# A change to a kernel

A Trainium2 kernel in raw Bass. Each change is traced through the code before it is run; then its result is given, and at the end why.

## The inputs

From the reference program:

~~~python
D_MODEL = 1024
BATCH = 1
SEQ = 1024
DEPTH = 2
DEC_BATCH = 8
DEC_SEQ = 16
PAST_LEN = 512
CHUNK = 64
N_MIXERS = 2
N_A = (DEPTH + 1) // 2
N_B = DEPTH // 2
A_HEADS = 16
A_KV_HEADS = 4
A_HEAD_DIM = D_MODEL // A_HEADS
A_GROUP = A_HEADS // A_KV_HEADS
IDX_HEADS = 8
IDX_DIM = 64
TOPK_MAX = 256
Q_BLOCK = 128
A_SPLITS = [A_HEADS * A_HEAD_DIM, A_KV_HEADS * A_HEAD_DIM, A_KV_HEADS * A_HEAD_DIM,
            IDX_HEADS * IDX_DIM, IDX_DIM, IDX_HEADS]
A_IN = sum(A_SPLITS)
GLA_HEADS = 4
GLA_DK = D_MODEL // 2 // GLA_HEADS
GLA_DV = D_MODEL // GLA_HEADS
GLA_RANK = 16
GLA_TAU = 16.0
GLA_CHUNK = 64
B_SPLITS = [GLA_HEADS * GLA_DK, GLA_HEADS * GLA_DK, GLA_HEADS * GLA_DV, D_MODEL, GLA_RANK]
B_IN = sum(B_SPLITS)
D_FF = 4 * D_MODEL
EPS = 1e-6
kernel_name = 'dsa_gla_streaming_encoder_step'
_drawn_inputs = setup_inputs
def setup_inputs(seed: int = 0) -> dict:
    key = jax.random.key(seed)
    ks = jax.random.split(key, 20)
    f32 = jnp.float32
    nrm = lambda k, shp, s: jax.random.normal(k, shp, f32) * s
    return {
        'x_prompt': nrm(ks[0], (BATCH, SEQ, D_MODEL), 1.0),
        'x_sample': nrm(ks[1], (DEC_BATCH, DEC_SEQ, D_MODEL), 1.0),
        'cache_k': nrm(ks[2], (N_A, DEC_BATCH, PAST_LEN, A_KV_HEADS, A_HEAD_DIM), 1.0),
        'cache_v': nrm(ks[3], (N_A, DEC_BATCH, PAST_LEN, A_KV_HEADS, A_HEAD_DIM), 1.0),
        'cache_kidx': nrm(ks[4], (N_A, DEC_BATCH, PAST_LEN, IDX_DIM), 1.0),
        'state_gla': nrm(ks[5], (N_B, DEC_BATCH, GLA_HEADS, GLA_DK, GLA_DV), 1.0),
        'norm_mix': 1.0 + nrm(ks[6], (DEPTH, D_MODEL), 0.01),
        'norm_ffn': 1.0 + nrm(ks[7], (DEPTH, D_MODEL), 0.01),
        'norm_final': 1.0 + nrm(ks[8], (D_MODEL,), 0.01),
        'a_w_in': nrm(ks[9], (N_A, D_MODEL, A_IN), D_MODEL ** -0.5),
        'a_w_o': nrm(ks[10], (N_A, A_HEADS * A_HEAD_DIM, D_MODEL), (A_HEADS * A_HEAD_DIM) ** -0.5),
        'b_w_in': nrm(ks[11], (N_B, D_MODEL, B_IN), D_MODEL ** -0.5),
        'b_w_a2': nrm(ks[12], (N_B, GLA_RANK, GLA_HEADS * GLA_DK), GLA_RANK ** -0.5),
        'b_b_a': nrm(ks[13], (N_B, GLA_HEADS * GLA_DK), 0.1),
        'b_norm': 1.0 + nrm(ks[14], (N_B, GLA_DV), 0.01),
        'b_w_o': nrm(ks[15], (N_B, GLA_HEADS * GLA_DV, D_MODEL), (GLA_HEADS * GLA_DV) ** -0.5),
        'ffn_w_up': nrm(ks[16], (DEPTH, D_MODEL, D_FF), D_MODEL ** -0.5),
        'ffn_w_down': nrm(ks[17], (DEPTH, D_FF, D_MODEL), D_FF ** -0.5),
    }
def setup_inputs(seed=0):
    import zlib
    import numpy as np
    out = dict(_drawn_inputs(seed))
    spreads = {}
    factors = {}
    for name, (base, spread) in spreads.items():
        noise = np.random.default_rng([zlib.crc32(name.encode()), seed]).standard_normal(out[name].shape)
        drawn = base * np.exp(spread * noise) if base else spread * noise
        out[name] = __import__('jax').numpy.asarray(drawn.astype(out[name].dtype))
    for name, factor in factors.items():
        out[name] = (out[name] * factor).astype(out[name].dtype)
    return out
~~~

## The kernel

This version passes the check below. Parts that the changes do not touch are left out, as marked.

~~~python
from contextlib import ExitStack
import numpy as np
import concourse.bass as bass
from concourse import mybir
F32 = mybir.dt.float32
F32R = mybir.dt.float32r
U32 = mybir.dt.uint32
BF16 = mybir.dt.bfloat16
F16 = mybir.dt.float16
ACT = mybir.ActivationFunctionType
ALU = mybir.AluOpType
AX = mybir.AxisListType
P = 128
D = 1024
KB = D // P
# ... lines 16 to 18 left out
TOK = NT * P
GRP = 3
NG = NT // GRP
GW = GRP * P
# ... lines 23 to 27 left out
GH, DK, DV, RANK = 4, 128, 256, 16
# ... lines 29 to 31 left out
CW = 256
# ... lines 33 to 40 left out
class Block:
    ended = []
    def __init__(self, nc, name):
        self.nc, self.name, self.ctx, self.sems = nc, name, ExitStack(), []
# ... lines 45 to 54 left out
    def sb(self, name, shape, dt=F32):
        return self.ctx.enter_context(self.nc.sbuf_tensor(f"{self.name}_{name}", shape, dt))
    def ps(self, name, shape, dt=F32):
        return self.ctx.enter_context(self.nc.psum_tensor(f"{self.name}_{name}", shape, dt))
    def sem(self, name):
        self.sems.append(self.nc.alloc_semaphore(f"{self.name}_{name}"))
        return self.sems[-1]
class TwoSlots:
    def __init__(self, *slots):
        self.slots = slots
    def __getitem__(self, at):
        return self.slots[at[1]][(at[0],) + tuple(at[2:])]
class Shared:
    def __init__(self, nc, ctx, name, ident, weights=True, raw0=None):
        def sb(what, shape, dt=F32):
            return ctx.enter_context(nc.sbuf_tensor(f"{name}_{what}", shape, dt))
        self.ident, self.sb = ident, sb
        self.xhi, self.xlo = sb("xT_hi", [P, KB, TOK], F32R), sb("xT_lo", [P, KB, TOK], F32R)
        if raw0 is not None:
            self.raw0 = raw0
        if weights:
            self.add_weights(first_raw=raw0 is not None)
# ... lines 77 to 80 left out
        sb = self.sb
# ... lines 82 to 86 left out
            self.whi, self.wlo = (TwoSlots(z, sb(f"w_{what}1", [P, KB, CW], F32R)) for z, what in ((self.hi0, "hi"), (self.lo0, "lo")))
        else:
            self.whi, self.wlo = sb("w_hi", [P, 2, KB, CW], F32R), sb("w_lo", [P, 2, KB, CW], F32R)
class TokenStage:
    XS = 4
    def __init__(self, b, sh, tag="", src_dram=None, src_sb=None, ready=None, gamma=None, y=None, order=None, banks=None, there=(), last_stored=None, u=None, junk=None, g=None):
        self.b, self.sh, self.src_dram, self.src_sb, self.gamma, self.y = b, sh, src_dram, src_sb, gamma, y
        self.ready = ready
        self.normed = gamma is not None
        self.order = order if order is not None else range(NT)
        self.tile_in = [b.sem(f"{tag}tile_in{i}") for i in range(self.XS)]
        if src_dram is not None:
            self.x = TwoSlots(*there, *(b.sb(f"{tag}x_in{i}", [P, D]) for i in range(len(there), self.XS)))
        self.there, self.last_stored = len(there), last_stored
        if y is None:
            self.psT = banks if banks is not None else b.ps(tag + "psT", [P, 2, 512])
            self.ring = self.psT.shape[1]
        else:
            self.stored = [b.sem(tag + "y_stored0"), b.sem(tag + "y_stored1")]
        if self.normed:
            self.junk = junk if junk is not None else b.sb(tag + "sq_junk", [P, D])
            self.g = g if g is not None else b.sb(tag + "gamma", [P, D])
            self.ss, self.ms, self.rstd = b.sb(tag + "sumsq", [P, NT]), b.sb(tag + "meansq", [P, NT]), b.sb(tag + "rstd", [P, NT])
            self.mhalf = b.sb(tag + "mhalf", [P, 1])
            self.u = u if u is not None else b.sb(tag + "u", [P, 2, D])
            self.gamma_in, self.sumsq_ready = b.sem(tag + "gamma_in"), b.sem(tag + "sumsq_ready")
            self.mhalf_ready, self.ms_ready, self.rstd_ready = b.sem(tag + "mhalf_ready"), b.sem(tag + "ms_ready"), b.sem(tag + "rstd_ready")
            self.u_ready = b.sem(tag + "u_ready")
        self.t_done, self.hi_done, self.lo_done = b.sem(tag + "t_done"), b.sem(tag + "thi_done"), b.sem(tag + "tlo_done")
# ... lines 116 to 185 left out
    def pe_transpose(self, e, t):
# ... lines 187 to 190 left out
        src = self.u[:, t % 2, :] if self.normed else self.tile(t)
# ... lines 192 to 199 left out
    def sp_store(self, e, t):
        e.wait_ge(self.u_ready, t + 1)
        e.dma_start(self.y(t), self.u[:, t % 2, :]).then_inc(self.stored[t % 2], 16)
# ... lines 203 to 207 left out
TERMS = ((0, 0), (0, 1), (1, 0))
def low_half(e, lo, raw, hi, parts=4):
    n = lo.shape[1] // parts
    for i in range(parts):
        part = slice(n * i, n * (i + 1))
        last = e.tensor_tensor(lo[:, part], raw[:, part], hi[:, part], ALU.subtract)
    return last
def wide_of(z):
# ... lines 216 to 223 stand in the diff
        self.pre = pre
        if banks is None:
            self.acc = b.ps("acc", [P, self.NA, 512])
# ... lines 227 to 230 left out
            own = b.sb("stage", [P, NB - (last_slot is not None), width])
# ... lines 232 to 236 left out
        self.whi_done, self.wlo_done = b.sem("whi_done"), b.sem("wlo_done")
        self.first, self.loaded = not preset, loaded
# ... lines 239 to 241 left out
        self.unit_done, self.unit_out, self.next_done = b.sem("unit_done"), b.sem("unit_out"), b.sem("next_done")
# ... lines 243 to 245 left out
        self.stored = [last_slot[1] if i == self.late else b.sem(f"stored{i}") for i in range(NB)]
# ... lines 247 to 249 left out
            self.res = b.sb("residual", [P, NB, self.cw])
        self.units = units = []
        orders = orders or {}
        for ci, c in enumerate(chunks):
            M = c["w"].shape[1]
            if c["form"] == "T":
                us = [dict(c=ci, g=g, j=j, m=min(P, M - j), n=GW) for g in orders.get(ci, range(NG)) for j in range(0, M, P)]
            else:
# ... lines 258 to 265 stand in the diff
            u["sig_before"] = x
        self.of = [[u for u in units if u["c"] == ci] for ci in range(len(chunks))]
# ... lines 268 to 273 left out
            self.n_stores.append(n)
# ... lines 275 to 281 stand in the diff
        return ci
    def first_part(self, r):
        return (slice(None), self.slot(0), slice(KB // 2 * r, KB // 2 * (r + 1)), slice(0, self.width(0)))
# ... lines 285 to 290 left out
    def act_first_hi(self, act, parts=(0, 1)):
        for r in parts:
            if not self.loaded:
                act.wait_ge(self.w0_in[r], 16)
            act.activation(self.sh.whi[self.first_part(r)], self.sh.raw[self.first_part(r)], ACT.Copy).then_inc(self.w0hi_done, 1)
    def dve_first_lo(self, dve, parts=(0, 1)):
        for r in parts:
            dve.wait_ge(self.w0hi_done, r + 1)
# ... lines 299 to 317 stand in the diff
        if ci >= 2:
# ... lines 319 to 325 stand in the diff
        low_half(e, self.sh.wlo[:, self.slot(ci), :, 0:M], self.sh.raw[:, self.slot(ci), :, 0:M],
                 self.sh.whi[:, self.slot(ci), :, 0:M].bitcast(F32), parts).then_inc(self.wlo_done, 1)
    def sp_load_res(self, sp, u):
        if self.residual is not None:
            if u["i"] >= self.NB:
                sp.wait_ge(self.unit_out, u["i"] - self.NB + 1)
# ... lines 332 to 334 left out
    def sp_store(self, sp, u):
        if u["stores"]:
            sp.wait_ge(self.unit_out, u["i"] + 1)
        for dst, view in u["stores"]:
            sp.dma_start(dst, view(self.stage[:, u["i"] % self.NB, :])).then_inc(self.stored[u["i"] % self.NB], 16)
# ... lines 340 to 352 stand in the diff
                sp.wait_ge(self.stored[s], self.n_stores[s])
    def pe_unit(self, pe, u):
        i, NA = u["i"], self.NA
        if u is self.of[u["c"]][0] and u["c"] > 0:
            pe.wait_ge(self.wlo_done, self.splits(u["c"]))
        if i >= NA:
            pe.wait_ge(self.unit_out, i - NA + 1)
        s, last, n = self.slot(u["c"]), KB * len(TERMS) - 1, 0
        w, x = (self.sh.whi, self.sh.wlo), (self.sh.xhi, self.sh.xlo)
        for k in range(KB):
            if i == 0 and self.first and k % (KB // 2) == 0:
                pe.wait_ge(self.w0lo_done, k // (KB // 2) + 1)
            for a, c in TERMS:
                if u["form"] == "T":
                    mm = pe.matmul(self.acc[0:u["m"], i % NA, 0:GW], w[a][:, s, k, u["j"]:u["j"] + u["m"]],
                                   x[c][:, k, u["g"] * GW:(u["g"] + 1) * GW], start=(n == 0), stop=(n == last))
                else:
                    mm = pe.matmul(self.acc[:, i % NA, 0:u["n"]], x[c][:, k, u["t"] * P:(u["t"] + 1) * P],
# ... lines 371 to 391 stand in the diff
            pe.wait_ge(self.wlo_done, self.splits(len(self.chunks)))
        pe.wait_ge(self.unit_out, i - self.NA + 1)
        s, last, n = self.slot(len(self.chunks)), KB * len(TERMS) - 1, 0
        w, xT = (self.sh.whi, self.sh.wlo), (self.sh.xhi, self.sh.xlo)
# ... lines 396 to 417 left out
    def act_sigmoid(self, act, u):
        i, s = u["i"], u["i"] % self.NB
        act.wait_ge(self.unit_done, i + 1 - self.pre)
        if i >= self.NB:
            act.wait_ge(self.unit_out, i - self.NB + 1)
        act.activation(self.sig[:, s, 0:u["n"]], self.acc[:, i % self.NA, 0:u["n"]], ACT.Sigmoid).then_inc(self.sig_done, 1)
# ... lines 424 to 430 stand in the diff
            if self.residual is not None:
                dve.wait_ge(self.res_in[s], 16 * (i // self.NB + 1))
                dve.tensor_tensor(cols, src, self.res[:, s, 0:n], ALU.add).then_inc(self.unit_out, 1)
            else:
                dve.tensor_tensor(cols, src, cols, ALU.add).then_inc(self.unit_out, 1)
        elif u["op"] == "silu":
            dve.wait_ge(self.sig_done, u["sig_before"] + 1)
            dve.tensor_tensor(self.stage[rows, s, 0:n], src, self.sig[rows, s, 0:n], ALU.mult).then_inc(self.unit_out, 1)
        elif u["op"] == "copy":
            dve.tensor_copy(self.stage[rows, s, 0:n], src).then_inc(self.unit_out, 1)
        else:
            dve.tensor_scalar(self.stage[rows, s, 0:n], src, u["op"], None, ALU.mult).then_inc(self.unit_out, 1)
# ... lines 443 to 451 stand in the diff
        for n in runs:
            now, us = us[:n], us[n:]
            out += [(0, u) for u in now] + [(1, u) for u in now]
        assert not us
        return out
# ... lines 457 to 462 left out
    def missing(self, hi):
        return hi > self.halves or (hi == self.halves and self.next_w is None)
    def whole(self, z, hi):
        return z[:, self.slot(hi), :, :]
    def sp_load_w(self, sp, hi):
        if self.missing(hi):
# ... lines 469 to 476 stand in the diff
    def act_w_hi(self, act, hi):
        if self.missing(hi):
            return
        loads = self.loads_before(hi) + 1 - self.there * (hi % 2)
        if loads:
            act.wait_ge(self.w_in[hi % 2], 16 * loads)
        if hi >= 2 and hi % 2 == 0:
            act.wait_ge(self.first_done, hi // 2)
        elif hi >= 2:
            act.wait_ge(self.unit_done, self.of[hi // 2 - 1][-1]["i"] + 1)
        act.activation(self.whole(self.sh.whi, hi), self.whole(self.sh.raw, hi), ACT.Copy).then_inc(self.whi_done, 1)
# ... lines 488 to 494 stand in the diff
        if x == 0:
            pe.wait_ge(self.wlo_done, self.halves)
        pe.wait_ge(self.unit_out, max(u["i"] for u in self.units if u["i"] % self.NA == x) + 1)
        s, last, n = self.slot(self.halves), KB * len(TERMS) - 1, 0
        w, xT = (self.sh.whi, self.sh.wlo), (self.sh.xhi, self.sh.xlo)
# ... lines 500 to 504 left out
        mm.then_inc(self.next_done, 1)
# ... lines 506 to 513 stand in the diff
        n, last = 0, self.KH * len(TERMS) - 1
        for k in range(self.KH):
# ... lines 516 to 520 left out
                n += 1
        if r == 1:
# ... lines 523 to 528 stand in the diff
        G = len(groups)
        gm = Wide(b, sh, groups, not loaded, h=h, residual=residual, next_w=next_w, loaded=loaded, orders={0: order} if order else None,
                  banks=banks, begun=begun, there=int(src_dram is None))
# ... lines 532 to 535 left out
        last = {u["t"]: u for u in gm.of[-1]}
        tail = TokenStage(b, sh, tag="next_", src_sb=h, ready=lambda e, t: e.wait_ge(gm.unit_out, last[t]["i"] + 1),
                          gamma=next_gamma, banks=st.psT if st else None)
        steps = [gm.steps(0, (3, 3, 3) if st else (4, 2, 3))] + [gm.steps(g) for g in range(1, G)]
        last_first = [u[-1] for u in gm.of]
        with b.program() as block:
# ... lines 542 to 609 left out
            def _(dve):
# ... lines 611 to 617 left out
                for g in range(G):
                    for r, u in steps[g]:
# ... lines 620 to 623 left out
                        if r == 1:
# ... lines 625 to 629 left out
                            if g < G - 1 and u is gm.of[g][-1]:
                                gm.make_w_lo(dve, 2 * g + 3)
                tail.dve_norm(dve, NT - 1)
                tail.dve_lo(dve, NT - 2)
# ... lines 634 to 643 stand in the diff
                b.sems.append(last_stored[0])
        if next_gamma is not None:
            last = {u["t"]: u for u in gm.of[-1]}
            tail = TokenStage(b, sh, tag="next_", src_sb=h, ready=lambda e, t: e.wait_ge(gm.unit_out, last[t]["i"] + 1),
                              gamma=next_gamma, banks=st.psT if st else None)
        spilled = b.sem("spilled") if spill else None
        kept = b.sem("kept") if keep else None
        ident_in = b.sem("ident_in") if ident_table is not None else None
        NCH = len(chunks)
# ... lines 653 to 656 left out
        with b.program() as block:
            @block.sync
            def _(sp):
                if st:
                    st.load(sp, 0)
                    if ident_table is not None:
                        sp.dma_start(sh.ident[:, :], ident_table).then_inc(ident_in, 16)
# ... lines 664 to 666 left out
                    gm.sp_first_w(sp)
                if st:
# ... lines 669 to 674 stand in the diff
                if NCH > 1 or next_w is not None:
                    gm.sp_load_w(sp, 1)
                if st:
                    for t in range(6, NT):
                        st.load(sp, t)
                if tail:
# ... lines 681 to 693 stand in the diff
                    sp.wait_ge(spilled, 16 * len(spill))
            @block.scalar
            def _(act):
# ... lines 697 to 716 left out
                for ci in range(1, NCH + 1):
                    if ci >= 2:
                        gm.act_w_hi(act, ci)
# ... lines 720 to 725 stand in the diff
                        if t >= 2:
# ... lines 727 to 742 left out
            def _(pe):
                if st:
# ... lines 745 to 747 left out
                    for t in range(NT):
                        for x in range(NT):
                            if t == max(x - 1, int(st.normed and x == 1)) and x > 0:
                                st.pe_transpose(pe, x)
# ... lines 752 to 761 stand in the diff
                        tail.pe_transpose(pe, u["t"] - 2)
                if tail:
                    tail.wait_ready(pe, GRP)
                    gm.pe_next_unit(pe, follow, 0)
# ... lines 766 to 771 stand in the diff
            @block.vector
            def _(dve):
                if st:
# ... lines 775 to 787 left out
                    for u in head_units[NT - 3:]:
                        gm.dve_evacuate(dve, u)
                elif not preset:
# ... lines 791 to 796 stand in the diff
                        tail.dve_norm(dve, u["t"] - 1)
                    if u["t"] >= 2:
                        tail.dve_lo(dve, u["t"] - 2)
                if tail:
# ... lines 801 to 807 stand in the diff
    NCH = FF // (FC * P)
# ... lines 809 to 815 left out
    S_END = DU * (NCH - 1)
# ... lines 817 to 839 left out
    with Block(nc, name) as b:
# ... lines 841 to 847 left out
        R = [block_of(sh.raw, r, half) for r in range(2) for half in range(2)]
# ... lines 849 to 873 left out
        copied, summed = b.sem("copied"), b.sem("summed")
# ... lines 875 to 877 left out
        dn_done, added, next_done = b.sem("dn_done"), b.sem("added"), b.sem("next_done")
# ... lines 879 to 889 left out
        X_OF = (streamed, X11, X12, streamed, X22, [xs[:, 0, :, :], xs[:, 1, :, :]], streamed)
# ... lines 891 to 1606 left out
    def __init__(self, b, score, done=None):
        self.score, self.top8 = score, b.sb("top8", [P, 8])
        self.top8_done, self.replaced, self.bias_done = b.sem("top8_done"), b.sem("replaced"), b.sem("bias_done")
        self.rounds = 0
        self.done = dict(done or {})
# ... lines 1612 to 1626 left out
    def __init__(self, b, score, y):
        self.score, self.y = score, y
        n = len(SEARCHED)
        self.f, self.zero = b.sb("probe", [P, n], U32), b.sb("zero", [P, n], U32)
        self.least, self.balance, self.accept = (b.sb(x, [P, n]) for x in ("least", "balance", "accept"))
        self.signs = b.sb("signs", [P, n, SEQ], BF16)
        self.begun, self.least_set = b.sem("begun"), b.sem("least_set")
        self.probed, self.balanced = b.sem("probed"), b.sem("balanced")
        self.judged, self.stepped, self.settled = b.sem("judged"), b.sem("stepped"), b.sem("settled")
# ... lines 1636 to 1674 left out
    def __init__(self, b, score, y):
        self.score, self.y = score, y
        self.sums, self.rank, self.mark = b.sb("found_sums", [P, SEQ]), b.sb("found_rank", [P, SEQ], F16), b.sb("found_mark", [P, SEQ], BF16)
        self.above, self.count, self.accept, self.need = (b.sb(f"found_{x}", [P, 1]) for x in ("above", "count", "accept", "need"))
        self.done, self.bias_done, self.n = b.sem("found_done"), b.sem("found_bias_done"), 0
# ... lines 1680 to 1722 left out
        gm = Gemm(b, sh, chunks, True, slot0, acc_ring=2, orders={len(chunks) - 1: (2, 0, 1)}, banks=banks, pre=2,
                  last_slot=(oT, last_stored, last_at))
# ... lines 1725 to 1731 left out
        slot = b.ps("slot", [P, 2, 2, 512])
# ... lines 1733 to 1743 left out
        summed, s_score_out = b.sem("summed"), b.sem("s_score_out")
# ... lines 1745 to 1751 left out
        plan, units = [], list(gm.units[FIRST:])
        rounds = [t for t in CHOICE if t not in SEARCHED for _ in range(ROUNDS)]
        bits = list(range(BITS + 1))
        steps = [[("s_new", 0, 0), ("s_turn", 0, 0)]]
# ... lines 1756 to 1832 left out
        for kind, x, ih in plan:
# ... lines 1834 to 2129 left out
    key_bank, prep_bank, bank_of, banks = {}, {}, {}, 1
# ... lines 2131 to 2144 left out
        first = start_of[SAMPLE] // GH4
# ... lines 2146 to 2187 left out
        slot = b.ps("slot", [P, 2, 2, 512])
# ... lines 2189 to 2547 left out
def project_and_level_phase(nc, name, sh, chunks, slot0, qT, kT, aT, w_a2, b_a, masks, starts, ends, A_d, qe_d, kdT_d, v, early, banks, last_slot):
    HW = GH * P
# ... lines 2550 to 2556 stand in the diff
        az, ez, lz = b.sb("az", [P, HW]), b.sb("ez", [P, HW]), b.sb("lz", [P, HW])
        la, bcum = b.sb("la", [P, HW]), b.sb("b", [P, 2, HW])
# ... lines 2559 to 2562 left out
        G = b.ps("G", [P, 2, 512])
# ... lines 2564 to 2579 left out
        product_list = [(t, i) for t in range(NT) for i in [NL] + levels_of(t)]
        lev_no = {x: n for n, x in enumerate(level_list)}
# ... lines 2582 to 2588 stand in the diff
        def unit():
            if units:
# ... lines 2591 to 2618 left out
        def halves(x, w):
            return x.rearrange("p (n two w) -> p n two w", two=2, w=w)
        with b.program() as block:
            @block.sync
            def _(sp):
# ... lines 2624 to 2634 left out
                    sp.dma_start(k[:, i, :, :], kT[:, cols].rearrange("(h p) n -> p h n", p=P)).then_inc(in_qk[i], 16)
                sp.dma_start(wa[0:RANK, :], w_a2).then_inc(wa_in, 16)
# ... lines 2637 to 2643 stand in the diff
                def load_early():
                    for stored in (A_stored, qe_stored, kdT_stored):
                        sp.wait_ge(stored[0], 16)
                        sp.wait_ge(stored[1], 16)
# ... lines 2648 to 2653 left out
                for kind, x, *more in plan:
# ... lines 2655 to 2661 left out
                    elif kind == "store":
                        i, rows = x % 2, slice(x * P, (x + 1) * P)
# ... lines 2664 to 2745 left out
                        mm.then_inc(kd_turned, 1)
# ... lines 2747 to 2754 stand in the diff
                        if t is gm.of[t["c"]][-1]:
                            gm.act_w_hi(act, 2 * t["c"] + more[0] + 2)
# ... lines 2757 to 2794 left out
            def _(dve):
                dve.wait_ge(const_in, 16 * 2)
                for kind, t, *more in plan:
# ... lines 2798 to 2819 left out
                    elif kind == "product":
# ... lines 2821 to 2827 left out
                            dve.tensor_tensor(dst, g, mk, ALU.mult).then_inc(g_out, 1)
# ... lines 2829 to 2836 stand in the diff
                        if t >= 1:
# ... lines 2838 to 2847 left out
def state_phase(nc, name, sh, A_d, qe_d, kdT_d, v, g, ends, b_norm, state, stream_of, prompt_state, sample_state, next_w, early, next_acc, g_stored):
    dS = next_acc[:, :, :].rearrange("p b (h n) -> p (b h) n", n=DV)
    HW = GH * P
    R = 3
# ... lines 2852 to 2861 left out
    with Block(nc, name) as b:
        rows, bn, mhalf = b.sb("rows", [P, DEC_B]), b.sb("bn", [P, DV]), b.sb("mhalf", [P, GH])
# ... lines 2864 to 2873 left out
        next_hi, next_lo, next_done = b.sem("next_hi"), b.sem("next_lo"), b.sem("next_done")
# ... lines 2875 to 3124 left out
def encoder(nc, x_prompt, x_sample, cache_k, cache_v, cache_kidx, state_gla, norm_mix, norm_ffn, norm_final,
# ... lines 3126 to 3138 left out
        return nc.dram_tensor(name, (rows, cols), F32, kind="Internal").ap()
    qT, qiT, wt, o = dram("qT", D, TOK), dram("qiT", IH * ID, TOK), dram("wt", TOK, IH), dram("o", TOK, D)
    gq, gk, ga = dram("gq", GH * DK, TOK), dram("gk", GH * DK, TOK), dram("ga", RANK, TOK)
    gv, gg, hd = dram("gv", TOK, D), dram("gg", TOK, D), dram("hd", TOK, D)
    x_sums = dram("x_sums", 3 * P, D // 2 // P * (TOK // 2))
    A_d, qe_d, kdT_d = dram("A", TOK, GH * P), dram("qe", TOK, GH * P), dram("kdT", TOK, GH * P)
    def either(p, s):
# ... lines 3146 to 3152 stand in the diff
        return lambda u: f(u) + g(u)
    def chunk(w, c0, n, form, op, out):
        return dict(w=w[:, c0:c0 + n], form=form, op=op, out=out)
    Block.ended = []
    with ExitStack() as ctx:
        ident = ctx.enter_context(nc.sbuf_tensor("ident", [P, P], F32))
        tile_of = lambda d: (lambda t: d[t * P:(t + 1) * P, :])
        QW, KW, IW = HEADS * HD, KVH * HD, IH * ID
        w0 = a_w_in[0]
        tail = A_IN - CW
        first = [chunk(w0, tail, CW, "N", "copy",
                       both(to_N(either(ki_p, ki_s), 0, ID, CW - IH - ID), to_N(tile_of(wt), 0, IH, CW - IH)))]
        first += [chunk(w0, QW + 2 * KW + c, CW, "T", "copy", to_T(qiT, c)) for c in range(0, IW, CW)]
        rest = [chunk(w0, QW, CW, "N", "copy", to_N(either(k_p, k_s))),
# ... lines 3167 to 3169 left out
        with ExitStack() as scope:
            score = scope.enter_context(nc.sbuf_tensor("score", [P, SCORE_AT[NT_P]], F32))
            s_bias = scope.enter_context(nc.sbuf_tensor("s_bias", [P, PAST + DEC_T], BF16))
            found = scope.enter_context(nc.sbuf_tensor("found", [P, len(SEARCHED)], U32))
            pre = [scope.enter_context(nc.sbuf_tensor(f"pre_{what}", [P, n], F32))
                   for what, n in (("k", PAST // P * KVH * HD), ("nk", 3 * KVH * HD), ("q", DEC_B * (P + DEC_T)))]
            oT = scope.enter_context(nc.sbuf_tensor("oT", [P, 4 * P], F32))
            n_rest = sum(NT if c["form"] == "N" else NG * CW // P for c in rest)
            q_last, o_last = nc.alloc_semaphore("q_last_stored"), nc.alloc_semaphore("o_last_stored")
            with ExitStack() as inner:
                sh = Shared(nc, inner, "proj0", ident)
                acc2 = inner.enter_context(nc.psum_tensor("acc2", [P, 2, 512], F32))
                acc2 = [acc2[:, i, :] for i in range(2)]
                assert sum(NT if c["form"] == "N" else NG * c["w"].shape[1] // P for c in first) % 4 == 1
                gemm_phase(nc, "proj0a", sh, first, src_dram=either(xp, xs), gamma=norm_mix[0], next_w=rest[0]["w"], ident_table=ident_table,
                           banks=[None, *acc2, None], follow="N",
                           keep=[(pre[0][:, :].rearrange("p (t r d) -> p t r d", t=NT_P, r=2)[:, :, r, :],
                                  ki_p.rearrange("(t p) c -> p t c", p=P)) for r in range(2)])
                begun = project_and_score_phase(nc, "proj0b", sh, rest, len(first) % 2, qiT, wt, score,
# ... lines 3189 to 3191 left out
            spare_x = spare_2.enter_context(nc.sbuf_tensor("spare_x", [P, 2 * D], F32, side="right"))
            ot_last = spare_2.enter_context(nc.sbuf_tensor("ot_last", [P, D], F32, side="right"))
            q_stores = 16 * ((n_rest - 1) // Gemm.NB + 1)
            attention_phase(nc, "att", ident, qT, k_p, v_p, score, c_k, c_v, k_s, v_s, s_bias, o, found, begun,
                            *pre, spare_w, spare_x, a_w_o[0][0:D // 2, 0:D // 2], oT, (q_last, q_stores), ot_last, o_last)
        w1 = b_w_in[0]
# ... lines 3198 to 3204 stand in the diff
        ends = ctx.enter_context(nc.sbuf_tensor("ends", [P, GH * (NT_P + DEC_B)], F32))
        with ExitStack() as scope:
# ... lines 3207 to 3209 left out
            with ExitStack() as inner:
                h = inner.enter_context(nc.sbuf_tensor("h0", [P, NT, D], F32))
                out_phase(nc, "out0", sh, [chunk(a_w_o[0], c, D // 2, "N", "resid", None) for c in range(0, D, D // 2)],
                          either(xp, xs), h, ffn_w_up[0][:, 0:CW], norm_ffn[0], src_dram=tile_of(o), loaded=True, order=ATT_ORDER,
                          there=[spare_x[:, i * D:(i + 1) * D] for i in range(2)], banks=ring,
# ... lines 3215 to 3221 stand in the diff
            gg_last = spare_3.enter_context(nc.sbuf_tensor("gg_last", [P, WW], F32, side="right"))
            early = [[z[:, i * HK:(i + 1) * HK] for z in (early_0, early_1)] for i in range(3)] + [[early_0[:, 3 * HK:]]]
            g_last, n_rest1 = nc.alloc_semaphore("g_last_stored"), NT * len(rest)
# ... lines 3225 to 3227 left out
        sh = Shared(nc, ctx, "end", ident, weights=False)
# ... lines 3229 to 3235 left out
        sh.add_weights(first_raw=True, split=True)
# ... lines 3237 to 3239 left out
        mlp_phase(nc, "mlp1", sh, h, ffn_w_up[1], ffn_w_down[1], norm_final, x_sums, y=either(yp, ys), banks=[acc_e[:, 0, :], acc_e[:, 1, :], None, None, None, None],
                  pre=2, s_hi=early_0[:, KB * CW:KB * CW + 4 * P].rearrange("p (f n) -> p f n", f=4).bitcast(F32R))
# ... lines 3242 to 3262 left out
~~~

## The check

Each version is built for the chip and then run in the instruction-level simulator with its race detector on. The run must end, and the outputs must be finite and agree with the reference within bounds. A version can fail by a data race, a semaphore race, a deadlock, NaN or inf, wrong values, a read of memory that it has not written, or a refusal by the build. The simulator fills memory that was never written with NaN and refuses most reads of bytes that still belong to an earlier tile.

## Change 1, to the kernel above

~~~diff
--- before.py
+++ after.py
@@ -216,8 +216,8 @@
     return z.rearrange("p k c -> p (k c)").rearrange("p (k c) -> p k c", k=KB // 2)
 class Gemm:
     NB = 4
-    def __init__(self, b, sh, chunks, preset, slot0=0, h=None, residual=None, next_w=None, acc_ring=4, loaded=False, orders=None, banks=None, pre=0, last_slot=None, next_wide=False):
-        self.next_wide = next_wide
+    def __init__(self, b, sh, chunks, preset, slot0=0, h=None, residual=None, next_w=None, acc_ring=4, loaded=False, orders=None, banks=None, pre=0, last_slot=None, next_halves=()):
+        self.next_halves = list(next_halves)
         self.b, self.sh, self.chunks, self.preset, self.h, self.residual = b, sh, chunks, preset, h, residual
         self.next_w, self.slot0 = next_w, slot0
         NB, self.NA = self.NB, acc_ring
@@ -258,8 +258,6 @@
                 us = [dict(c=ci, g=t // GRP, t=t, m=P, n=M) for t in orders.get(ci, range(NT))]
             for u in us:
                 u["i"], u["op"], u["form"] = len(units), c["op"], c["form"]
-                u["narrow"] = c["form"] == "T" and M <= 32
-                u["p0"] = 32 * u["g"] if u["narrow"] else 0
                 u["stores"] = c["out"](u) if c["out"] else []
                 units.append(u)
         for x, u in enumerate(u for u in units if u["op"] == "silu"):
@@ -275,7 +273,12 @@
     def slot(self, ci):
         return (self.slot0 + ci) % 2
     def width(self, ci):
-        return CW if ci == len(self.chunks) else self.chunks[ci]["w"].shape[1]
+        return CW if ci >= len(self.chunks) else self.chunks[ci]["w"].shape[1]
+    def following(self, ci):
+        return self.next_halves[ci - len(self.chunks)] if self.next_halves else self.next_w
+    def missing(self, ci):
+        n = len(self.next_halves) or int(self.next_w is not None)
+        return ci >= len(self.chunks) + n
     def loads_before(self, ci):
         return ci // 2 - (ci % 2 == 0)
     def splits(self, ci):
@@ -299,19 +302,19 @@
             dve.tensor_tensor(self.sh.wlo[self.first_part(r)], self.sh.raw[self.first_part(r)],
                               self.sh.whi[self.first_part(r)].bitcast(F32), ALU.subtract).then_inc(self.w0lo_done, 1)
     def sp_load_w(self, sp, ci):
-        if ci > len(self.chunks) or (ci == len(self.chunks) and self.next_w is None):
+        if self.missing(ci):
             return
-        src = self.next_w if ci == len(self.chunks) else self.chunks[ci]["w"]
+        src = self.following(ci) if ci >= len(self.chunks) else self.chunks[ci]["w"]
         if ci == 2 and self.first:
             sp.wait_ge(self.w0lo_done, 2)
         elif ci > 2:
             sp.wait_ge(self.wlo_done, self.splits(ci - 2))
         dst = self.sh.raw[:, self.slot(ci), :, 0:self.width(ci)]
-        if ci == len(self.chunks) and self.next_wide:
+        if ci >= len(self.chunks) and self.next_halves:
             dst = wide_of(dst)
         sp.dma_start(dst, src.rearrange("(k p) n -> p k n", p=P)).then_inc(self.w_in[ci % 2], 16)
     def act_w_hi(self, act, ci):
-        if ci > len(self.chunks) or (ci == len(self.chunks) and self.next_w is None):
+        if self.missing(ci):
             return
         M = self.width(ci)
         act.wait_ge(self.w_in[ci % 2], 16 * (self.loads_before(ci) + 1))
@@ -319,7 +322,7 @@
             act.wait_ge(self.unit_done, self.of[ci - 2][-1]["i"] + 1 - self.pre)
         act.activation(self.sh.whi[:, self.slot(ci), :, 0:M], self.sh.raw[:, self.slot(ci), :, 0:M], ACT.Copy).then_inc(self.whi_done, 1)
     def make_w_lo(self, e, ci, parts=4):
-        if ci > len(self.chunks) or (ci == len(self.chunks) and self.next_w is None):
+        if self.missing(ci):
             return
         M = self.width(ci)
         e.wait_ge(self.whi_done, self.splits(ci))
@@ -340,13 +343,15 @@
     def sp_first_res(self, sp):
         for u in self.units[:self.NB]:
             self.sp_load_res(sp, u)
-    def sp_chunks(self, sp):
+    def sp_chunks(self, sp, after):
         for ci in range(len(self.chunks)):
             self.sp_load_w(sp, ci + 2)
             for u in self.of[ci]:
                 self.sp_store(sp, u)
                 if u["i"] + self.NB < len(self.units):
                     self.sp_load_res(sp, self.units[u["i"] + self.NB])
+                if u["i"] in after:
+                    after[u["i"]](sp)
     def sp_end(self, sp):
         for s in range(self.NB):
             if self.n_stores[s] and s != self.late:
@@ -371,21 +376,17 @@
                                    w[a][:, s, k, 0:u["n"]], start=(n == 0), stop=(n == last))
                 n += 1
         mm.then_inc(self.unit_done, 1)
-    def pe_narrow(self, pe, us):
-        i0, NA = us[0]["i"], self.NA
-        pe.wait_ge(self.wlo_done, self.splits(us[0]["c"]))
-        if us[-1]["i"] >= NA:
-            pe.wait_ge(self.unit_out, us[-1]["i"] - NA + 1)
-        assert us[0]["c"] == len(self.chunks) - 1
-        s, last, n = self.slot(us[0]["c"]), KB * 2 - 1, 0
-        for k in range(KB):
-            for x in (self.sh.xhi, self.sh.xlo):
-                for u in us:
-                    mm = pe.matmul(self.acc[u["p0"]:u["p0"] + u["m"], u["i"] % NA, 0:GW], self.sh.raw[:, s, k, 0:u["m"]],
-                                   x[:, k, u["g"] * GW:(u["g"] + 1) * GW].bitcast(F32), start=(n == 0), stop=(n == last))
-                    if n == last:
-                        mm.then_inc(self.unit_done, 1)
+    def pe_next_first(self, pe, x):
+        if x == 0:
+            pe.wait_ge(self.wlo_done, self.splits(len(self.chunks)))
+        pe.wait_ge(self.unit_out, max(u["i"] for u in self.units if u["i"] % self.NA == x) + 1)
+        s, last, n = self.slot(len(self.chunks)), KB // 2 * len(TERMS) - 1, 0
+        w, xT = [wide_of(z[:, s, :, :]) for z in (self.sh.whi, self.sh.wlo)], (self.sh.xhi, self.sh.xlo)
+        for k in range(KB // 2):
+            for a, c in TERMS:
+                mm = pe.matmul(self.acc[:, x, :], xT[c][:, k, x * P:(x + 1) * P], w[a][:, k, :], start=(n == 0), stop=False)
                 n += 1
+        mm.then_inc(self.next_done, 1)
     def pe_next_unit(self, pe, form, x):
         i = len(self.units) + x
         if x == 0:
@@ -424,7 +425,7 @@
     def dve_evacuate(self, dve, u):
         self.wait_unit(dve, u)
         i, m, n, s = u["i"], u["m"], u["n"], u["i"] % self.NB
-        rows = slice(u["p0"], u["p0"] + m)
+        rows = slice(0, m)
         src = self.acc[rows, i % self.NA, 0:n]
         if u["op"] == "resid":
             cols = self.h[:, u["t"], u["c"] * n:(u["c"] + 1) * n]
@@ -443,9 +444,9 @@
 class Wide(Gemm):
     KH = KB // 2
     def __init__(self, b, sh, groups, preset, slot0=0, h=None, residual=None, next_w=None, loaded=False, orders=None,
-                 banks=None, begun=0, last_slot=None, there=0):
+                 banks=None, begun=0, last_slot=None, there=0, split=0):
         super().__init__(b, sh, groups, preset, slot0, h, residual, next_w, loaded=loaded, orders=orders, banks=banks, last_slot=last_slot)
-        self.begun, self.halves, self.there = begun, 2 * len(groups), there
+        self.begun, self.halves, self.there, self.split = begun, 2 * len(groups), there, split
         self.first_done = b.sem("first_done")
     def steps(self, g, runs=(3, 3, 3)):
         us, out = list(self.of[g]), []
@@ -469,8 +470,8 @@
             return
         if hi == 2 and self.first:
             sp.wait_ge(self.w0lo_done, 2)
-        elif hi > 2:
-            sp.wait_ge(self.wlo_done, hi - 2)
+        elif hi - 2 > self.split:
+            sp.wait_ge(self.wlo_done, hi - 2 - self.split)
         dst = self.whole(self.sh.raw, hi)
         sp.dma_start(dst if hi == self.halves else wide_of(dst), self.source(hi).rearrange("(k p) n -> p k n", p=P))\
             .then_inc(self.w_in[hi % 2], 16)
@@ -488,7 +489,7 @@
     def make_w_lo(self, e, hi, parts=1):
         if self.missing(hi):
             return
-        e.wait_ge(self.whi_done, hi)
+        e.wait_ge(self.whi_done, hi - self.split)
         low_half(e, self.whole(self.sh.wlo, hi), self.whole(self.sh.raw, hi),
                  self.whole(self.sh.whi, hi).bitcast(F32), parts).then_inc(self.wlo_done, 1)
     def pe_next_unit(self, pe, x):
@@ -506,8 +507,8 @@
     def pe_step(self, pe, r, u):
         i, NA, g = u["i"], self.NA, u["c"]
         hi = 2 * g + r
-        if u is self.of[g][0] and hi > 0:
-            pe.wait_ge(self.wlo_done, hi)
+        if u is self.of[g][0] and hi > self.split:
+            pe.wait_ge(self.wlo_done, hi - self.split)
         if r == 0 and i >= NA:
             pe.wait_ge(self.unit_out, i - NA + 1)
         w, x = (wide_of(self.whole(self.sh.whi, hi)), wide_of(self.whole(self.sh.wlo, hi))), (self.sh.xhi, self.sh.xlo)
@@ -523,6 +524,38 @@
             mm.then_inc(self.unit_done, 1)
         elif u is self.of[g][-1]:
             mm.then_inc(self.first_done, 1)
+RANKS_AFTER = 11
+class Ranks:
+    STEP = 32
+    def __init__(self, b, sh, w, out):
+        self.sh, self.w, self.out = sh, w, out
+        self.raw, self.x = b.sb("rank_raw", [P, KB, RANK]), b.sb("rank_x", [P, KB, TOK])
+        self.acc, self.stage = b.ps("rank_acc", [P, 512]), b.sb("rank_stage", [NG * self.STEP, GW])
+        self.loaded, self.whole = b.sem("rank_in"), b.sem("rank_whole")
+        self.summed, self.evacuated, self.stored = b.sem("rank_summed"), b.sem("rank_out"), b.sem("rank_stored")
+    def sp_load(self, sp):
+        sp.dma_start(self.raw[:, :, :], self.w.rearrange("(k p) n -> p k n", p=P)).then_inc(self.loaded, 16)
+    def dve_whole(self, dve, k):
+        dve.tensor_tensor(self.x[:, k, :], self.sh.xhi[:, k, :].bitcast(F32), self.sh.xlo[:, k, :].bitcast(F32), ALU.add).then_inc(self.whole, 1)
+    def pe_products(self, pe):
+        pe.wait_ge(self.loaded, 16)
+        for k in range(KB):
+            pe.wait_ge(self.whole, k + 1)
+            for g in range(NG):
+                mm = pe.matmul(self.acc[self.STEP * g:self.STEP * g + RANK, 0:GW], self.raw[:, k, :],
+                               self.x[:, k, g * GW:(g + 1) * GW], start=(k == 0), stop=(k == KB - 1))
+        mm.then_inc(self.summed, 1)
+    def dve_evacuate(self, dve):
+        dve.wait_ge(self.summed, 1)
+        for g in range(NG):
+            rows = slice(self.STEP * g, self.STEP * g + RANK)
+            dve.tensor_copy(self.stage[rows, :], self.acc[rows, 0:GW]).then_inc(self.evacuated, 1)
+    def sp_store(self, sp):
+        sp.wait_ge(self.evacuated, NG)
+        for g in range(NG):
+            sp.dma_start(self.out[:, g * GW:(g + 1) * GW], self.stage[self.STEP * g:self.STEP * g + RANK, :]).then_inc(self.stored, 16)
+    def sp_end(self, sp):
+        sp.wait_ge(self.stored, 16 * NG)
 def out_phase(nc, name, sh, groups, residual, h, next_w, next_gamma, src_dram=None, loaded=False, order=None, there=(), banks=None,
               begun=0, last_stored=None):
     with Block(nc, name) as b:
@@ -634,10 +667,11 @@
                 tail.dve_lo(dve, NT - 1)
                 dve.wait_ge(gm.next_done, 2)
 def gemm_phase(nc, name, sh, chunks, preset=False, slot0=0, src_dram=None, gamma=None, residual=None, h=None, next_w=None,
-               next_gamma=None, spill=(), loaded=False, order=None, there=(), banks=None, pre=0, follow=None, last_stored=None, ident_table=None, keep=(), next_wide=False):
+               next_gamma=None, spill=(), loaded=False, order=None, there=(), banks=None, pre=0, follow=None, last_stored=None, ident_table=None, keep=(), next_halves=(), ranks=None):
     with Block(nc, name) as b:
         st = tail = None
-        gm = Gemm(b, sh, chunks, preset, slot0, h, residual, next_w, loaded=loaded, orders={0: order} if order else None, banks=banks, pre=pre, next_wide=next_wide)
+        gm = Gemm(b, sh, chunks, preset, slot0, h, residual, next_w, loaded=loaded, orders={0: order} if order else None, banks=banks, pre=pre, next_halves=next_halves)
+        rk = Ranks(b, sh, *ranks) if ranks else None
         if src_dram is not None:
             st = TokenStage(b, sh, src_dram=src_dram, gamma=gamma, banks=b.ps("psT", [P, 4, 512]), order=order, there=there, last_stored=last_stored)
             if last_stored is not None:
@@ -669,6 +703,8 @@
                     for t in range(1, 4):
                         st.load(sp, t)
                 gm.sp_first_res(sp)
+                if rk:
+                    rk.sp_load(sp)
                 if st:
                     for t in range(4, 6):
                         st.load(sp, t)
@@ -681,13 +717,15 @@
                     tail.load_gamma(sp)
                 for dst, src in spill:
                     sp.dma_start(dst, src).then_inc(spilled, 16)
-                gm.sp_chunks(sp)
+                gm.sp_chunks(sp, {RANKS_AFTER: rk.sp_store} if rk else {})
                 if keep:
                     for u in gm.of[0]:
                         sp.wait_ge(gm.stored[u["i"] % gm.NB], u["stored_before"] + 16 * len(u["stores"]))
                 for dst, src in keep:
                     sp.dma_start(dst, src).then_inc(kept, 16)
                 gm.sp_end(sp)
+                if rk:
+                    rk.sp_end(sp)
                 if keep:
                     sp.wait_ge(kept, 16 * len(keep))
                 if spill:
@@ -720,6 +758,8 @@
                     if chunks[ci - 1]["op"] == "silu":
                         for u in gm.of[ci - 1]:
                             gm.act_sigmoid(act, u)
+                for ci in range(NCH + 1, NCH + len(next_halves)):
+                    gm.act_w_hi(act, ci)
                 if tail:
                     for t in range(NT):
                         tail.act_sumsq(act, t)
@@ -752,10 +792,9 @@
                         st.wait_ready(pe, t + 1)
                         gm.pe_unit(pe, head_units[t])
                 for u in body_units:
-                    if not u["narrow"]:
-                        gm.pe_unit(pe, u)
-                    elif u is gm.of[u["c"]][0]:
-                        gm.pe_narrow(pe, gm.of[u["c"]])
+                    gm.pe_unit(pe, u)
+                    if rk and u["i"] == RANKS_AFTER:
+                        rk.pe_products(pe)
                 for u in tail_units:
                     gm.pe_unit(pe, u)
                     if u["t"] >= 2:
@@ -766,6 +805,9 @@
                     tail.pe_transpose(pe, NT - 2)
                     tail.pe_transpose(pe, NT - 1)
                     gm.pe_next_unit(pe, follow, 1)
+                elif next_halves:
+                    gm.pe_next_first(pe, 0)
+                    gm.pe_next_first(pe, 1)
                 elif follow:
                     gm.pe_next_unit(pe, follow, 0)
                     gm.pe_next_unit(pe, follow, 1)
@@ -791,6 +833,12 @@
                     gm.dve_first_lo(dve)
                 for u in gm.units[:pre] + body_units:
                     gm.dve_evacuate(dve, u)
+                    if rk and 2 <= u["i"] < 2 + KB:
+                        rk.dve_whole(dve, u["i"] - 2)
+                    if rk and u["i"] == RANKS_AFTER:
+                        rk.dve_evacuate(dve)
+                for ci in range(NCH + 1, NCH + len(next_halves)):
+                    gm.make_w_lo(dve, ci, 1)
                 for u in tail_units:
                     gm.dve_evacuate(dve, u)
                     if u["t"] >= 1:
@@ -801,7 +849,7 @@
                     tail.dve_norm(dve, NT - 1)
                     tail.dve_lo(dve, NT - 2)
                     tail.dve_lo(dve, NT - 1)
-                if follow:
+                if follow or next_halves:
                     dve.wait_ge(gm.next_done, 2)
 def mlp_phase(nc, name, sh, h, w_up, w_down, next_gamma, x_sums, next_w=None, y=None, banks=None, pre=0, s_hi=None):
     FC, W2, TB = 4, D // 2, NT_P // 2
@@ -2550,7 +2598,7 @@
     NL = len(LEVELS)
     XR = 3
     with Block(nc, name) as b:
-        gm = Wide(b, sh, chunks, True, slot0, banks=banks, last_slot=last_slot)
+        gm = Wide(b, sh, chunks, True, slot0, banks=banks, last_slot=last_slot, begun=2, there=1, split=1)
         mask, start = b.sb("mask", [P, NL + 1, P]), b.sb("start", [P, 2, HW])
         wa, a = b.sb("wa", [RANK + 1, HW]), b.sb("a", [RANK + 1, 2, P])
         q, k = b.sb("q", [P, 2, GH, P]), b.sb("k", [P, 2, GH, P])
@@ -2582,7 +2630,7 @@
         g_no = {x: m for m, x in enumerate(product_list)}
         last_lev = {t: lev_no[t, levels_of(t)[-1]] for t in range(NT)}
         last_g = {t: g_no[t, levels_of(t)[-1]] for t in range(NT)}
-        units = [x for g in range(len(chunks)) for x in gm.steps(g, (3, 3, 3) if g else (4, 2, 3))]
+        units = [x for g in range(len(chunks)) for x in gm.steps(g, (3, 3, 3) if g else (4, 2, 3))][gm.begun:]
         plan = []
         def step(*what):
             plan.append(what)
@@ -2637,7 +2685,7 @@
                 sp.dma_start(wa[RANK:RANK + 1, :], b_a.rearrange("(a n) -> a n", a=1)).then_inc(wa_in, 16)
                 sp.wait_ge(ones_done, 1)
                 load(0)
-                gm.sp_load_w(sp, 1)
+                gm.sp_load_w(sp, 2)
                 sp.dma_start(start[:, :, :], starts.rearrange("(a r) n -> a r n", a=1).broadcast_to([P, 2, HW])).then_inc(const_in, 16)
                 sp.dma_start(mask[:, :, :], masks.rearrange("l s t -> s l t")).then_inc(const_in, 16)
                 load(1)
@@ -2747,8 +2795,6 @@
             @block.scalar
             def _(act):
                 for kind, t, *more in plan:
-                    if kind == "decay" and t == 2:
-                        gm.act_w_hi(act, 1)
                     if kind == "unit":
                         if more[0] == 1:
                             gm.act_evacuate(act, t)
@@ -2829,8 +2875,6 @@
                         else:
                             dve.wait_ge(g_out, m)
                             dve.copy_predicated(dst, mk.bitcast(U32), g).then_inc(g_out, 1)
-                    elif kind == "decay" and t == 2:
-                        gm.make_w_lo(dve, 1)
                     elif kind == "unit" and t is gm.of[t["c"]][-1]:
                         gm.make_w_lo(dve, 2 * t["c"] + more[0] + 2)
                     elif kind == "to_end":
@@ -3146,7 +3190,7 @@
         return lambda t: p[t * P:(t + 1) * P, :] if t < NT_P else s[:, :]
     def to_T(dst, r0, cols=CW):
         return lambda u: [(dst[r0 + u["j"]:r0 + u["j"] + u["m"], u["g"] * GW:(u["g"] + 1) * GW],
-                           lambda s, p0=u["p0"], m=u["m"]: s[p0:p0 + m, :])]
+                           lambda s, m=u["m"]: s[0:m, :])]
     def to_N(tile, c0=0, n=CW, s0=0):
         return lambda u: [(tile(u["t"])[:, c0:c0 + n], lambda s: s[:, s0:s0 + n])]
     def both(f, g):
@@ -3198,7 +3242,6 @@
         HK = GH * DK
         first = [chunk(w1, c, CW, "T", DK ** -0.5, to_T(gq, c)) for c in range(0, HK, CW)]
         first += [chunk(w1, HK + c, CW, "T", "copy", to_T(gk, c)) for c in range(0, HK, CW)]
-        first += [chunk(w1, 2 * HK + 2 * D, RANK, "T", "copy", to_T(ga, 0))]
         WW = D // 2
         rest = [chunk(w1, 2 * HK + c, WW, "N", "copy", to_N(tile_of(gv), c, WW)) for c in range(0, D, WW)]
         rest += [chunk(w1, 2 * HK + D + c, WW, "N", "copy", to_N(tile_of(gg), c, WW)) for c in range(0, D, WW)]
@@ -3215,7 +3258,8 @@
                           last_stored=(o_last, 16 * (KVH // 2 * 2 * (HEADS // KVH) + 4)))
                 spare_2.close()
                 mlp_phase(nc, "mlp0", sh, h, ffn_w_up[0], ffn_w_down[0], norm_mix[1], x_sums, next_w=first[0]["w"], banks=[*ring[:3], None, None, None], pre=2)
-                gemm_phase(nc, "proj1a", sh, first, preset=True, next_w=rest[0]["w"][0:WW, :], next_wide=True,
+                gemm_phase(nc, "proj1a", sh, first, preset=True, next_halves=[rest[0]["w"][WW * r:WW * (r + 1), :] for r in range(2)],
+                           ranks=(w1[:, 2 * HK + 2 * D:2 * HK + 2 * D + RANK], ga),
                            spill=[(tile_of(hd)(t), h[:, t, :]) for t in range(NT)], banks=ring, pre=2)
             early_0 = ctx.enter_context(nc.sbuf_tensor("early_0", [P, 3 * HK + D], F32, side="right"))
             early_1 = spare_3.enter_context(nc.sbuf_tensor("early_1", [P, 3 * HK], F32, side="right"))
~~~

### Trace

**Step 1. The diff, hunk by hunk.**
- Gemm ctor: `next_wide` becomes the list `next_halves`.
- Units lose `narrow` and `p0`.
- `width`, new `following` and `missing` allow ci beyond len(chunks).
- `sp_load_w`, `act_w_hi`, `make_w_lo` use them; they touch raw, whi, wlo and w_in, whi_done, wlo_done.
- `sp_chunks` takes a dict `after`.
- `pe_narrow` goes; `pe_next_first` writes acc banks 0 and 1 and increments next_done.
- `dve_evacuate` rows start at 0.
- Wide gains `split`, which shifts waits on whi_done and wlo_done.
- New class Ranks: rank_raw, rank_x, rank_acc, rank_stage and five semaphores.
- `gemm_phase` calls Ranks from SP, PE and DVE, and adds ACT and DVE loops for ci = NCH+1.
- `project_and_level_phase`: begun=2, there=1, split=1, two unit steps dropped, load 2 in place of load 1, hi/lo of half 1 removed.
- `to_T` loses p0; `first` loses the rank chunk; the proj1a call changes.

**Step 2. Sizes.** TOK = 8·128 + 8·16 = 1152, so NT = 9, NG = 3, GW = 384. `first` has 4 T chunks of 256 columns, 6 units each: units 0 to 23, NA = 4, pre = 2. The successors are ci = 4 (slot 0) and ci = 5 (slot 1).

**Step 3. Loads in proj1a.** `sp_chunks` issues ci = 2, 3, 4, 5. `missing(5)` tests 5 >= 4+2, false; so it loads. Source rows 0:512 and 512:1024 of a 512-wide matrix rearrange to [128,4,512], and `wide_of` turns [128,8,256] into the same shape. Load 4 waits for splits(2), load 5 for splits(3). w_in[1] gets ci 1, 3, 5: act waits 16·(2+1) = 48, three loads. w_in[0] gets 2, 4: 16·(1+1) = 32. Counts match.

**Step 4. Does ci = 5 overwrite live weights?** whi slot 1 is read by chunk 3. `act_w_hi(5)` waits unit_done for `of[3][-1]["i"] + 1 - pre` = 22, which is every product of this phase. `make_w_lo(5)` waits whi_done, so it inherits that. The new ACT loop is range(5, 6), one trip, after ci = 4. The caller of `make_w_lo` for ci 1 to 4 is in left-out lines. ACT's loop ends at NCH, and the new DVE loop pairs with the added ACT one.

**Step 5. `pe_next_first`.** It waits wlo_done for splits(4), then unit_out: x = 0 has max unit 20, wait 21; x = 1 has unit 21, wait 22. DVE evacuates all 24, with `make_w_lo(5)` between; that call needs only unit_done 22 and load 5, neither of which needs the next products. Twelve matmuls per bank, K blocks 0 to 3, tokens x·128, 512 columns: exactly one bank. First has start true, none stop. Two increments meet `wait_ge(gm.next_done, 2)`.

**Step 6. Ranks: could it deadlock?** DVE makes block k after evacuating unit k+2, so all eight exist after unit 9. PE runs products after unit 11, which waits unit_out 8. DVE waits `summed` after evacuating unit 11. SP waits `evacuated` 3 after storing unit 11 and only then issues load 4; chunks 2 and 3 were requested before that. PE's products need none of SP's later work, since rank_raw was requested at the start. No cycle.

**Step 7. Ranks in PSUM.** Three groups are open at once in rank_acc. Does one `start` clear another's bits? Outputs start at partitions 0, 32, 64 with 16 rows each. The Trainium skill's PSUM page gives the cleared zone as bank × written quadrants, and calls groups in different quadrants of one bank independent. Each g has its own quadrant and its own start at k = 0. The start partitions are legal column tiles. The final matmul carries `summed`; the TensorE page states that matmuls complete in program order, so all three groups are in.

**Step 8. Ranks operands.** rank_x is xhi + xlo bitcast to F32, both in SBUF and written before the phase; nothing in proj1a rewrites them. Matmul operands are both F32. Only rows 32g..32g+15 of acc and stage are read, and those are written. Columns 3072:3088 of 3088 exist. Stores are [16,384] into ga [16,1152]; `sp_end` waits 48 for three stores.

**Step 9. Space.** Per partition: xhi and xlo 73,728, raw/whi/wlo 49,152, h 36,864, rank_x 36,864, rank_raw 512, rank_stage 1,536, stage about 6,144, ident and ends 768: 205,568 bytes, against the SBUF page's about 208 KiB. By that figure about 7 KiB remains, but lines 3207 to 3209 and other holders are left out. PSUM adds one bank beside a ring of apparently four.

**Step 10. proj1b semaphores.** `loads` for hi=2 is 0+1 = 1; hi=3 is 1+1-1 = 1; hi=4 is 2. Real loads on w_in[0]: 2, 4, 6; on w_in[1]: 3, 5, 7. `make_w_lo(2)` waits whi_done 1, the first increment. `pe_step` for hi=1 skips its wait (1 > 1 false); its halves were made in proj1a. hi=2 waits wlo_done 1, the last, hi=7, waits 6. Load 3 needs no wait, as raw slot 1 was consumed in proj1a; load 4 waits 1, the low half of hi=2. With split=0 every expression reduces to the old one.

**Step 11. Dropped steps.** steps(0,(4,2,3)) begins (0,u0)(0,u1)(0,u2)(0,u3)(1,u0). Slicing at 2 drops exactly the two sums already begun, tiles 0 and 1. first_done is raised by u8 at r=0, which remains. Is load 2 issued twice? The trigger lines in SP are left out; a trigger on a group's first step would have been (0,u0), now dropped, which the explicit `sp_load_w(sp, 2)` replaces. Without a wait it targets raw slot 0, whose half-0 low part was made in proj1a, so it is safe.

**Step 12. Carrying state across.** Slot 0 must be half 0 in proj1b, so slot0 must be 0; the call is left out, though proj0b's uses `len(first) % 2`, which here gives 0. Its banks must be ring 0 and 1, also unseen. Nothing in proj1a after `pe_next_first` touches them; G is a separate tensor. Completion of the last wlo write has no semaphore waiter; ordering there lies in the left-out end of a Block.

**Step 13. Removed names.** `pe_narrow`'s waits protected only its own products. `p0` is gone from `to_T` and `dve_evacuate`; pe_unit writes from row 0, consistent. Another caller of `sp_chunks` without `after` is not visible.

**Step 14. Weighing.** No printed line gives a fault. The riskiest new access is the second half's write to whi/wlo slot 1, closed by the wait for unit_done 22; next is the carried sum in banks 0 and 1, closed by unit_out 21 and 22 and by `[gm.begun:]`. What remains is space, and the left-out slot0, bank and load-trigger lines. The forecast is that it passes.

Verdict before the run: it passes the check (chance of passing: 83 in 100).

### Result

The version failed with a semaphore race.

~~~text
SemaphoreRace: DVE (I-14469) increments semaphore 139:proj1a_wlo_done from 4 to 5 and is not ordered after PE (I-14342)'s wait for it >= 4, which can be met by Pool (I-13754) (incremented it to 4) and also by this update: on hardware the wait may pass after either.
~~~

## Trying a fix

The DVE raises `proj1a_wlo_done` from 4 to 5 unordered with the PE's wait for 4, whose fourth count comes from Pool. The change's DVE call `gm.make_w_lo(dve, ci, 1)` for ci = 5 is the fifth increment; the PE wait is `pe.wait_ge(self.wlo_done, self.splits(len(self.chunks)))` in `pe_next_first`. The DVE call waits only for `whi_done`, which ACT raises after `unit_done` 22. Neither shows that Pool finished the low half of ci = 4, nor that the PE passed its wait. Thus increment 5 could stand in for Pool's. The repair must order it after Pool's fourth increment. A DVE wait for the preceding half's count does that and leaves the early second half on the DVE. No other printed counter shows this slip.

~~~diff
--- before.py
+++ after.py
@@ -839,4 +839,5 @@
                         rk.dve_evacuate(dve)
                 for ci in range(NCH + 1, NCH + len(next_halves)):
+                    dve.wait_ge(gm.wlo_done, gm.splits(ci - 1))
                     gm.make_w_lo(dve, ci, 1)
                 for u in tail_units:
~~~

The DVE now passes 4 before it adds the fifth, so the PE's wait can be met only by the four earlier halves. The wait stands after all 24 evacuations, and the low half of ci = 4 needs only its load, ACT and finished products, so no cycle is expected. No memory is added. The risk left is a second fault in the carried state of proj1b, whose slot, bank and load lines are left out. Chance of passing: 82 in 100.

The patched version passed the check.

The run confirms that the new wait removes the race; the patched version was not run on a chip. It cures the fault and gives up the freedom of DVE's second low half to run beside Pool's last one. "The repair must order it after Pool's fourth increment" is too strong: a semaphore of its own for the DVE's low half would do too. That Pool's count is the low half of ci = 4 rests on left-out lines.

## Why change 1 failed

For a wait for at least a count, an increment that it did not count and that could stand in for a counted one is safe only if ordered after the wait or after the counted increments. Before the change only one half followed the chunks, so this later DVE update did not exist. The chip could be harmed too, though this was not run: the Trainium skill's overview says that engines run in parallel and synchronise only through semaphores.

The trace in hindsight. Step 4 came nearest. It said that the caller of `make_w_lo` for ci 1 to 4 was not printed, then "the new DVE loop pairs with the added ACT one", and never asked which engine raises `wlo_done` in each case. Step 5 took `splits(4)` as settled, without listing the increments that could make up that number.

The printed code excludes DVE as the producer from ci = 2 on. Its loop over `gm.units[:pre] + body_units` holds no `make_w_lo`. Making ci = 2 before that loop would block: `act_w_hi(2)` needs unit_done 4, hence units 2 to 5, and unit 4 needs a `unit_out` that DVE has not yet given. So another engine makes those low halves, and the new loop adds a second incrementing engine.

Step 5 also misplaced that call: it follows the `body_units` loop instead of standing among the evacuations. Because the second incrementing engine can be read from the printed lines, Step 14's "No printed line gives a fault" is false.

To carry over. When a change adds an increment to a counting semaphore, list every increment with its engine, and for each wait that does not count the new one check that it is ordered after that wait or after the increments that the wait counts.
